# A change to a kernel

A Trainium2 kernel in raw Bass. Each change is traced through the code before it is run; then its result is given, and at the end why.

## The inputs

From the reference program:

~~~python
D_MODEL = 1024
BATCH = 1
SEQ = 512
DEPTH = 2
DEC_BATCH = 8
DEC_SEQ = 8
PAST_LEN = 2048
PAGE_SIZE = 128
N_MIXERS = 2
N_MLA_LAYERS = (DEPTH + 1) // 2
N_GLA_LAYERS = DEPTH // 2
D_FF = 2816
FFN_RESID = 0.5
EPS = 1e-6
MLA_HEADS = 8
MLA_Q_LORA = 384
MLA_KV_LORA = 256
MLA_NOPE = 128
MLA_ROPE = 64
MLA_V = 128
MLA_SCALE = (MLA_NOPE + MLA_ROPE) ** -0.5
ROPE_THETA = 10000.0
Q_BLOCK = 128
GLA_HEADS = 4
GLA_DK = D_MODEL // 2 // GLA_HEADS
GLA_DV = D_MODEL // GLA_HEADS
GLA_GATE_RANK = 16
GLA_GATE_NORM = 16.0
GLA_CHUNK = 64
kernel_name = 'hybrid_mla_gla_macaron_step'
_drawn_inputs = setup_inputs
def setup_inputs(seed: int = 0) -> dict:
    key = jax.random.key(seed)
    ks = jax.random.split(key, 24)
    n_pages = PAST_LEN // PAGE_SIZE
    n_pool = (DEC_BATCH * n_pages * 5) // 4
    def w(k, shape, fan_in):
        return jax.random.normal(k, shape, jnp.float32) * fan_in ** -0.5
    def gain(k, shape):
        return 1.0 + 0.02 * jax.random.normal(k, shape, jnp.float32)
    return {
        'x_prompt': jax.random.normal(ks[0], (BATCH, SEQ, D_MODEL), jnp.float32),
        'x_sample': jax.random.normal(ks[1], (DEC_BATCH, DEC_SEQ, D_MODEL), jnp.float32),
        'cache_ckv': jax.random.normal(ks[2], (N_MLA_LAYERS, n_pool, PAGE_SIZE, MLA_KV_LORA), jnp.float32),
        'cache_kpe': jax.random.normal(ks[3], (N_MLA_LAYERS, n_pool, PAGE_SIZE, MLA_ROPE), jnp.float32),
        'state_gla': 0.5 * jax.random.normal(ks[4], (N_GLA_LAYERS, DEC_BATCH, GLA_HEADS, GLA_DK, GLA_DV), jnp.float32),
        'page_table': jax.random.permutation(ks[5], n_pool)[:DEC_BATCH * n_pages].reshape(DEC_BATCH, n_pages).astype(jnp.int32),
        'norm_g': gain(ks[6], (DEPTH, 6, D_MODEL)),
        'ffn_w_in': w(ks[7], (DEPTH, 2, D_MODEL, 2 * D_FF), D_MODEL),
        'ffn_w_out': w(ks[8], (DEPTH, 2, D_FF, D_MODEL), D_FF),
        'mla_w_down': w(ks[9], (N_MLA_LAYERS, D_MODEL, MLA_Q_LORA + MLA_KV_LORA + MLA_ROPE), D_MODEL),
        'mla_g_q': gain(ks[10], (N_MLA_LAYERS, MLA_Q_LORA)),
        'mla_w_uq': w(ks[11], (N_MLA_LAYERS, MLA_Q_LORA, MLA_HEADS * (MLA_NOPE + MLA_ROPE)), MLA_Q_LORA),
        'mla_g_kv': gain(ks[12], (N_MLA_LAYERS, MLA_KV_LORA)),
        'mla_w_uk': w(ks[13], (N_MLA_LAYERS, MLA_KV_LORA, MLA_HEADS, MLA_NOPE), MLA_KV_LORA),
        'mla_w_uv': w(ks[14], (N_MLA_LAYERS, MLA_KV_LORA, MLA_HEADS, MLA_V), MLA_KV_LORA),
        'mla_w_o': w(ks[15], (N_MLA_LAYERS, MLA_HEADS * MLA_V, D_MODEL), MLA_HEADS * MLA_V),
        'gla_w_in': w(ks[16], (N_GLA_LAYERS, D_MODEL, 2 * GLA_HEADS * GLA_DK + 2 * GLA_HEADS * GLA_DV), D_MODEL),
        'gla_w_gk1': w(ks[17], (N_GLA_LAYERS, D_MODEL, GLA_GATE_RANK), D_MODEL),
        'gla_w_gk2': w(ks[18], (N_GLA_LAYERS, GLA_GATE_RANK, GLA_HEADS * GLA_DK), GLA_GATE_RANK),
        'gla_b_gk': 0.1 * jax.random.normal(ks[19], (N_GLA_LAYERS, GLA_HEADS * GLA_DK), jnp.float32),
        'gla_g_norm': gain(ks[20], (N_GLA_LAYERS, GLA_DV)),
        'gla_w_o': w(ks[21], (N_GLA_LAYERS, GLA_HEADS * GLA_DV, D_MODEL), GLA_HEADS * GLA_DV),
    }
def setup_inputs(seed=0):
    import zlib
    import numpy as np
    out = dict(_drawn_inputs(seed))
    spreads = {}
    factors = {'mla_g_q': 2.794, 'gla_g_norm': 5.458}
    for name, (base, spread) in spreads.items():
        noise = np.random.default_rng([zlib.crc32(name.encode()), seed]).standard_normal(out[name].shape)
        drawn = base * np.exp(spread * noise) if base else spread * noise
        out[name] = __import__('jax').numpy.asarray(drawn.astype(out[name].dtype))
    for name, factor in factors.items():
        out[name] = (out[name] * factor).astype(out[name].dtype)
    return out
~~~

## The kernel

This version passes the check below. Parts that the changes do not touch are left out, as marked.

~~~python
from contextlib import ExitStack
import numpy as np
import concourse.bass as bass
from concourse import mybir
F32 = mybir.dt.float32
F32R = mybir.dt.float32r
ALU = mybir.AluOpType
ACT = mybir.ActivationFunctionType
AX = mybir.AxisListType
P = 128
D_MODEL, SEQ, DEC_BATCH, DEC_SEQ = 1024, 512, 8, 8
D_FF = 2816
EPS = 1e-6
FFN_RESID = 0.5
DT = D_MODEL // P
FT = D_FF // P
TOK = SEQ + DEC_BATCH * DEC_SEQ
HALF = TOK // 2
SLOTS = 3
SLOT_W = 8 * P
OUT_SPLIT = (8, 7, 7)
RING = 6
HEADS, NOPE, ROPE, VD = 8, 128, 64, 128
Q_LORA, KV_LORA = 384, 256
QT, KT = Q_LORA // P, KV_LORA // P
N_POOL, PAGE, PAST = 160, 128, 2048
PAGES = PAST // PAGE
MLA_SCALE = (NOPE + ROPE) ** -0.5
NEW = DEC_BATCH * DEC_SEQ
QR = HEADS * DEC_SEQ
QB = SEQ // P
ATT = HEADS * QB
MLA_IN = QT + KT + 1
MLA_BLOCKS = MLA_IN + HEADS + 2 + 2 + DT
MLA_UNITS = 2 * MLA_IN + 4 + 4 * HEADS + HEADS + 2 * QB + KT + 2 * DT
LOOK = 4
S_BANK = (0, 1, 6, 7)
PAIRS = DEC_BATCH // 2
GROUPS = PAGES // 4
SP_PAGES = 2
KEYS = 4 * PAGE
GH, DK, DV = 4, 128, 256
GATE_RANK, GATE_NORM = 16, 16.0
GATE_ONE = 32
GLA_IN = 1 + 2 * GH + 2 * DT
TT = 5
GLA_BLOCKS = GLA_IN + DT
LEVELS = 7
GLA_UNITS = 2 * GLA_IN + 4 * TT + TT + GH * (LEVELS + 1 + 4) + 2 * GH + 2 * DT
GLA_STORES = 1
STAGES = ["ffn", "mla", "ffn", "ffn", "gla", "ffn"]
PRE_GAIN = [0, 2, 4, 6, 8, 10]
POST_GAIN = [1, 3, 5, 7, 9, 11]
def hybrid_step(nc, io, stages=STAGES):
    pre_gain = PRE_GAIN
    post_gain = [None] + POST_GAIN
    with ExitStack() as ctx:
        def sem(name):
            return ctx.enter_context(nc.semaphore(name))
        at = [(nc.sbuf_base + 63) // 64 * 64]
        def sb(name, shape, dt=F32, offset=None):
            if offset is None:
                offset = at[0]
                at[0] += (int(np.prod(shape[1:])) * 4 + 31) // 32 * 32
            return nc.alloc_sbuf_tensor_at(name, shape, dt, offset=offset)
        psum = ctx.enter_context(nc.psum_tensor("psum", [P, 8, 512], F32))
# ... lines 67 to 74 left out
        raw = [sb(f"raw{i}", [P, SLOT_W]) for i in range(SLOTS)]
        w_hi = [sb(f"w_hi{i}", [P, SLOT_W], F32R) for i in range(SLOTS)]
        w_lo = [sb(f"w_lo{i}", [P, SLOT_W], F32R) for i in range(SLOTS)]
# ... lines 78 to 86 left out
        ident = sb("ident", [P, P])
# ... lines 88 to 124 left out
        C_W = PAGES * (KV_LORA + ROPE) * 4
# ... lines 126 to 159 left out
        SS = 6
# ... lines 161 to 166 left out
        masked_s = sb("masked_s", [NEW, 2, NEW], offset=work_at + 8 * SEQ)
        zmin = sb("zmin", [P, TT, GH * DK], offset=g_at + 24 * W4)
        lmask = sb("lmask", [P, LEVELS + 1, P], offset=tail_at)
        tri = sb("tri", [P, P + NEW], offset=tail_at + (LEVELS + 1) * P * 4)
        gc_at = tail_at + (LEVELS + 1) * P * 4 + (P + NEW) * 4
        glast = sb("glast", [P, GH, QB + DEC_BATCH], offset=gc_at)
        g_norm = sb("g_norm", [P, DV // P + DEC_BATCH], offset=gc_at + 192)
        eps_v = sb("eps_v", [P, 1], offset=gc_at + 192 + 64)
        assert gc_at + 192 + 96 <= nc.sbuf_usable_end, (gc_at, nc.sbuf_usable_end)
        s_h_in, s_const, s_gain = sem("s_h_in"), sem("s_const"), sem("s_gain")
        s_raw = [sem(f"s_raw{i}") for i in range(SLOTS)]
        s_hi, s_lo = sem("s_hi"), sem("s_lo")
        s_used = sem("s_used")
        s_unit, s_evicted = sem("s_unit"), sem("s_evicted")
        s_silu, s_gu, s_guhi, s_gulo = sem("s_silu"), sem("s_gu"), sem("s_guhi"), sem("s_gulo")
        s_sq, s_acc = sem("s_sq"), sem("s_acc")
        s_stat, s_root = sem("s_stat"), sem("s_root")
        s_rst, s_rpre = sem("s_rst"), sem("s_rpre")
        s_yn, s_hnew = sem("s_yn"), sem("s_hnew")
        s_xhi, s_xlo = sem("s_xhi"), sem("s_xlo")
        s_hsq, s_hacc = sem("s_hsq"), sem("s_hacc")
        s_out = sem("s_out")
        s_mla_c, s_ukt, s_uvf = sem("s_mla_c"), sem("s_ukt"), sem("s_uvf")
# ... lines 190 to 215 left out
        H = [slice(0, HALF), slice(HALF, TOK)]
        FB, FO = 2 * FT, DT * len(OUT_SPLIT)
        n_st = len(stages)
# ... lines 219 to 225 left out
        def pair_unit(j, hf):
            return 2 * hf + j if j < 2 else 2 * j + hf
        M_SUM = 2 * MLA_IN
        M_Q = M_SUM + 4
        M_K = M_Q + 4 * HEADS
        M_V = M_K + HEADS
        M_L = M_V + 2 * QB
        M_O = M_L + KT
# ... lines 234 to 253 left out
        for kind, _, _ in g_plan:
            g_unit.append(u)
            u += 2 if kind == "in" else 1
        G_SUM = u
        G_O = G_SUM + 2 * GH
        assert G_O + 2 * DT == GLA_UNITS, (G_O + 2 * DT, GLA_UNITS)
        gla_used = [3, 4] + [u + 2 for (kind, _, _), u in zip(g_plan, g_unit) if kind == "in"]
        N_X = GH * LEVELS
# ... lines 262 to 265 left out
        def x_of(i):
            return i // LEVELS, i % LEVELS
        def halves(tile, lv):
            b = P >> (lv + 1)
            n = TOK if lv >= 4 else SEQ
            v = tile[:, 0:n].rearrange("p (j c) -> p j c", c=2 * b)
            return v[:, :, 0:b], v[:, :, b:2 * b], v[:, :, b - 1:b].to_broadcast([P, n // (2 * b), b])
        def rows_of(t):
            return P if t < QB else NEW
        def load_pages(eng, u0, landed, lo, hi):
            eng.wait_ge(s_table, 16)
            eng.wait_ge(s_o, HEADS)
            eng.wait_ge(s_evicted, u0 + M_O)
            eng.wait_ge(s_qpes, HEADS)
            for b in range(DEC_BATCH):
                if b >= SLOTS:
                    eng.wait_ge(s_pv, b - SLOTS + 1)
                for g in range(GROUPS):
                    with eng.Fori(lo, hi) as i:
                        page = eng.value_load(table[0:1, bass.ds(PAGES * b + 4 * g + i, 1)], min_val=0,
                                              max_val=N_POOL - 1)
                        eng.dma_start(cache[b % SLOTS][:, 4 * g + i, :],
                                      io["cache"][page]).then_inc(landed[b % SLOTS][g], 16)
        blk = ctx.enter_context(nc.Block())
        @blk.sync
        def _(sp):
            sp.dma_start(h[:, :, H[0]], io["x_t"][:, :, H[0]]).then_inc(s_h_in, 16)
            sp.dma_start(gains[:, :], io["gains"]).then_inc(s_const, 16)
            def load(n, src, slot, width):
                if not (isinstance(n, int) and n < SLOTS):
                    sp.wait_ge(s_lo, n - (SLOTS - 1))
                sp.dma_start(raw[slot][:, 0:width], src).then_inc(s_raw[slot], 16)
            def ffn(st):
                b0, f = first_block[st], ffn_no[st]
                w_in, w_out = io["ffn_in"], io["ffn_out"]
                for j in range(2):
                    load(b0 + j, w_in[f, j], (b0 + j) % SLOTS, SLOT_W)
                    if st == 0 and j == 0:
                        sp.dma_start(h[:, :, H[1]], io["x_t"][:, :, H[1]]).then_inc(s_h_in, 16)
                with sp.Fori(0, (FB - 2) // 6) as i:
                    for j in range(6):
                        load(b0 + 2 + 6 * i + j, w_in[f, 2 + 6 * i + j], (b0 + 2 + j) % SLOTS, SLOT_W)
                b1 = b0 + FB
                with sp.Fori(0, DT) as m:
                    k0 = 0
                    for c, nk in enumerate(OUT_SPLIT):
                        load(b1 + 3 * m + c, w_out[f, m, :, k0 * P:(k0 + nk) * P], (b1 + c) % SLOTS, nk * P)
                        k0 += nk
            def mla(st):
                n0, u0 = first_block[st], first_unit[st]
                srcs = [io["mla_down"][j] for j in range(MLA_IN)] + [io["mla_uq"][j] for j in range(HEADS)]
                srcs += [io["mla_uk"][j] for j in range(2)] + [io["mla_uv"][j] for j in range(2)]
                srcs += [io["mla_wo"][m] for m in range(DT)]
                def load_n(j):
                    load(n0 + j, srcs[j], (n0 + j) % SLOTS, srcs[j].shape[1])
                for j in range(MLA_IN):
                    load_n(j)
                sp.dma_start(rope_tab[:, :], io["rope_tab"]).then_inc(s_mla_c, 16)
                sp.dma_start(mask[:, :], io["mask"]).then_inc(s_mla_c, 16)
                sp.dma_start(mla_g[:, :], io["mla_g"]).then_inc(s_mla_c, 16)
                sp.dma_start(table[:, :], io["page_table"]).then_inc(s_table, 16)
                for j in range(MLA_IN, MLA_IN + HEADS):
                    load_n(j)
                sp.wait_ge(s_evicted, u0 + M_SUM + 4)
                sp.dma_start(uk_t[:, :, :], io["mla_uk_t"]).then_inc(s_ukt, 16)
                sp.wait_ge(s_ckv, KT)
                sp.dma_start(io["ckv_t"], ckv[:, :, :]).then_inc(s_out, 16)
                sp.wait_ge(s_kpe, 1)
                sp.dma_start(io["kpe_t"], kpe[:, :]).then_inc(s_out, 16)
                for j in range(MLA_IN + HEADS, MLA_IN + HEADS + 4 + SLOTS):
                    load_n(j)
                load_pages(sp, u0, s_cache, 0, SP_PAGES)
                sp.wait_ge(s_score, GROUPS * DEC_BATCH)
                sp.dma_start(uv_f[:, :, :], io["mla_uv_f"]).then_inc(s_uvf, 16)
                for j in range(MLA_BLOCKS - DT + SLOTS, MLA_BLOCKS):
                    load_n(j)
            def gla(st):
                n0 = first_block[st]
                sp.wait_ge(s_lo, n0)
                for dst, name in ((lmask, "lmask"), (tri, "tri"), (g_norm, "g_norm")):
                    sp.dma_start(dst[:, :] if name != "lmask" else dst[:, :, :], io[name]).then_inc(g_const, 16)
                def load_n(j):
                    src = io["gla_in"][j] if j < GLA_IN else io["gla_wo"][j - GLA_IN]
                    load(n0 + j, src, (n0 + j) % SLOTS, SLOT_W)
                for j in range(4):
                    load_n(j)
                sp.wait_ge(s_rpre, 2 * st + 2)
                sp.dma_start(gk2[:, :], io["gk2"]).then_inc(g_const, 16)
                for j in range(4, GLA_IN + SLOTS):
                    load_n(j)
                sp.wait_ge(g_att, GH * LEVELS)
                sp.wait_ge(g_att_s, 3 * GH)
                for b in range(SS):
                    sp.dma_start(st_s[b][:, :, :], io["state_gla"][b]).then_inc(g_load[b], 16)
                sp.wait_ge(g_se, GH * QB)
                sp.dma_start(io["state_p"], state[0][:, :, :]).then_inc(s_out, 16)
                for b in range(DEC_BATCH):
                    sp.wait_ge(g_sne, 2 * (b + 1))
                    sp.dma_start(io["state_s"][b], st_s[b % SS][:, :, :]).then_inc(g_store[b % SS], 16)
                    if b + SS < DEC_BATCH:
                        sp.wait_ge(g_store[b % SS], 16)
                        sp.dma_start(st_s[b % SS][:, :, :], io["state_gla"][b + SS]).then_inc(g_load[b % SS], 16)
                for i in range(SS):
                    sp.wait_ge(g_store[i], 32 if i + SS < DEC_BATCH else 16)
                for j in range(GLA_IN + SLOTS, GLA_BLOCKS):
                    load_n(j)
            sp.dma_start(ident[:, :], io["ident"]).then_inc(s_const, 16)
            for st, kind in enumerate(stages):
                {"ffn": ffn, "mla": mla, "gla": gla}[kind](st)
            sp.wait_ge(s_hnew, 2 * DT * n_st)
            sp.dma_start(io["y_t"], h[:, :, :]).then_inc(s_out, 16)
            sp.wait_ge(s_out, 16 * (1 + 2 * stages.count("mla") + GLA_STORES * stages.count("gla")))
        @blk.scalar
        def _(act):
            def split_hi(slot, landed, used=None):
                act.wait_ge(s_raw[slot], landed)
                if used is not None:
                    act.wait_ge(*used)
                act.activation(w_hi[slot][:, :], raw[slot][:, :], ACT.Copy).then_inc(s_hi, 1)
            def landed(n):
                return 16 * (n // SLOTS + 1)
            def root(count, dst, hf):
                act.wait_ge(s_stat, count)
                act.activation(dst, bank[6 + hf][:, 0:HALF], ACT.Sqrt, bias=eps_d[:, 0:1]).then_inc(s_root, 1)
            def chain(b, hf, ks=range(DT)):
                for k in ks:
                    c = 2 * DT * b + DT * hf + k
                    if b == 0:
                        act.wait_ge(s_h_in, 16 * (hf + 1))
                        act.wait_ge(s_gain, 2)
                    else:
                        act.wait_ge(s_hnew, c - 2 * DT + 1)
                    gk = pre_gain[b] * DT + k
                    act.activation(x_hi[:, k, H[hf]], h[:, k, H[hf]], ACT.Identity,
                                   scale=gain_s[:, gk:gk + 1]).then_inc(s_xhi, 1)
                    if c >= 2:
                        act.wait_ge(s_hacc, c - 1)
                    act.activation(sqp[:, c % 2, :], h[:, k, H[hf]], ACT.Square).then_inc(s_hsq, 1)
            def roots_pre(st):
                root(stat_pre[st] + 1, r_pre[:, H[0]], 0)
                root(stat_pre[st] + 2, r_pre[:, H[1]], 1)
            def silu(u, hf):
                act.wait_ge(s_evicted, u + 1)
                act.activation(work[:, hf, :], work[:, hf, :], ACT.Silu).then_inc(s_silu, 1)
            def gate_hi(n, i, hf):
                act.wait_ge(s_gu, n + 1)
                act.activation(gu_hi[:, i, H[hf]], work[:, 2 + hf, :], ACT.Copy).then_inc(s_guhi, 1)
            def square(y, m, hf, ev, acc_n=None):
                act.wait_ge(s_evicted, ev)
                if acc_n is not None:
                    act.wait_ge(s_acc, acc_n)
                act.activation(work[:, hf, :], y[:, m, H[hf]], ACT.Square).then_inc(s_sq, 1)
# ... lines 418 to 436 left out
                def split_out(m, c):
                    n = n0 + c + 2
                    used = (s_unit, v0 + 2 * m) if c == 0 else (s_used, 2 * DT * f + 2 * m + c)
                    split_hi(n % SLOTS, landed(n) + 16 * m, used)
# ... lines 441 to 460 left out
            def mix_out(st, n0, v0):
                with act.Fori(0, 2) as i:
                    for m in range(3):
                        n = n0 + m + 2
                        split_hi(n % SLOTS, landed(n) + 16 * i, (s_unit, v0 + 2 * m + 6 * i))
                        for hf in range(2):
                            square(y_mix, m + 3 * i, hf, v0 + 2 * m + hf + 1 + 6 * i)
                a0, b = 2 * DT * st, st + 1
                n = n0 + DT
                split_hi(n % SLOTS, landed(n), (s_unit, v0 + 12))
                square(y_mix, 6, 0, v0 + 13)
                square(y_mix, 7, 0, v0 + 14, a0 + 13)
                root(stat_post[b] + 1, work[:, 2, :], 0)
                chain(b, 0, range(0, 4))
                split_hi((n + 1) % SLOTS, landed(n + 1), (s_unit, v0 + 15))
                chain(b, 0, range(4, 8))
                square(y_mix, 6, 1, v0 + 15)
                square(y_mix, 7, 1, v0 + 16, a0 + 15)
                root(stat_post[b] + 2, work[:, 3, :], 1)
                split_hi((n + 2) % SLOTS, landed(n + 2), (s_unit, v0 + 16))
                chain(b, 1)
            def mla(st):
                n0, u0 = first_block[st], first_unit[st]
                def split_n(j):
                    split_hi((n0 + j) % SLOTS, landed(n0 + j), (s_unit, u0 + mla_used[j - 3]))
# ... lines 486 to 505 left out
                def out_hi(hd):
                    act.wait_ge(s_o, hd + 1)
                    act.activation(x_hi[:, hd, 0:SEQ], bank[4 + hd % 2], ACT.Copy).then_inc(s_ohi, 1)
# ... lines 509 to 533 left out
                def pages(x):
                    for j in (1, 2):
                        act.wait_ge(s_tr, 3 * x + j + 1)
                        if x >= 2 and j == 1:
                            act.wait_ge(s_score, x - 1)
                        r = P if j == 1 else ROPE
                        act.activation(c_t[x % 2][0:r, j, :], bank[4 + j][0:r, :], ACT.Copy).then_inc(s_cta, 1)
# ... lines 541 to 563 left out
                mix_out(st, n0 + MLA_BLOCKS - DT, u0 + M_O)
            def gla(st):
                n0, u0 = first_block[st], first_unit[st]
                def split_n(j):
                    split_hi((n0 + j) % SLOTS, landed(n0 + j), (s_unit, u0 + gla_used[j - 3]))
                def level_exp(i):
                    if i < N_X:
                        hd, lv = x_of(i)
                        n = TOK if lv >= 4 else SEQ
                        act.wait_ge(g_dif, 2 * (i + 1))
                        act.activation(xl[i % 3][:, 0:n], xl[i % 3][:, 0:n], ACT.Exp).then_inc(g_exp, 1)
# ... lines 575 to 619 left out
                        u = u0 + G_SUM + 2 * hd + hf
                        act.wait_ge(s_unit, u + 1)
                        act.activation(o_r[:, hd, H[hf]], bank[u % RING][:, 0:HALF], ACT.Sqrt,
                                       bias=eps_v[:, 0:1]).then_inc(g_root, 1)
                for m in range(DT):
                    act.wait_ge(g_og, m + 1)
                    act.activation(x_hi[:, m, :], o_t[:, m, :], ACT.Copy).then_inc(g_ohi, 1)
                mix_out(st, n0 + GLA_IN, u0 + G_O)
            split_hi(0, 16)
            split_hi(1, 16)
            chain(0, 0)
            split_hi(2, 16)
            chain(0, 1)
            for st, kind in enumerate(stages):
                {"ffn": ffn, "mla": mla, "gla": gla}[kind](st)
        @blk.gpsimd
        def _(pool):
            def split_lo(slot, n1):
                pool.wait_ge(s_hi, n1)
                pool.tensor_tensor(w_lo[slot][:, :], raw[slot][:, :], w_hi[slot][:, :].bitcast(F32),
                                   ALU.subtract).then_inc(s_lo, 1)
            def low(n):
                split_lo(n % SLOTS, n + 1)
            def hacc(b, hf, ks=range(DT)):
                for k in ks:
                    c = 2 * DT * b + DT * hf + k
                    pool.wait_ge(s_hsq, c + 1)
                    if k == 0:
                        if b > 0:
                            pool.wait_ge(s_rst, 2 * (b - 1) + hf + 1)
                        pool.tensor_copy(acc[:, H[hf]], sqp[:, c % 2, :]).then_inc(s_hacc, 1)
                    else:
                        pool.wait_ge(s_hacc, c)
                        pool.tensor_tensor(acc[:, H[hf]], acc[:, H[hf]], sqp[:, c % 2, :], ALU.add).then_inc(s_hacc, 1)
            def ffn(st):
                b0 = first_block[st]
# ... lines 656 to 673 left out
            def mix_out(st, n0):
                with pool.Fori(0, 2) as i:
                    for m in range(3):
                        split_lo((n0 + m + 2) % SLOTS, n0 + m + 3 + 3 * i)
                low(n0 + DT)
                hacc(st + 1, 0, range(0, 4))
                low(n0 + DT + 1)
                hacc(st + 1, 0, range(4, 8))
                low(n0 + DT + 2)
                hacc(st + 1, 1)
            def mla(st):
                n0 = first_block[st]
                for j in range(3, MLA_BLOCKS - DT + 2):
                    low(n0 + j)
                load_pages(pool, first_unit[st], s_cache_p, SP_PAGES, 4)
                mix_out(st, n0 + MLA_BLOCKS - DT)
            def gla(st):
                n0 = first_block[st]
                def k_mul(i):
                    if i < N_X:
                        hd, lv = x_of(i)
                        pool.wait_ge(g_exp, i + 1)
                        first = halves(xl[i % 3], lv)[0]
                        pool.tensor_tensor(first, first, halves(qk[:, GH + hd, :], lv)[0], ALU.mult).then_inc(g_xk, 1)
                low(n0 + 3)
                xi = n_a = n_s = 0
                for (kind, a, c), u in zip(g_plan, g_unit):
# ... lines 701 to 705 left out
                    if kind == "lev":
# ... lines 707 to 709 left out
                        if c > 0:
                            pool.wait_ge(s_evicted, first_unit[st] + u + 1)
                            if c > 1:
                                pool.wait_ge(g_att, n_a)
                            pool.tensor_tensor(att_p[:, a, :], att_p[:, a, :], masked[:, n_a % 2, :], ALU.add).then_inc(g_att, 1)
                            n_a += 1
                    if kind == "levs" and c > 4:
                        pool.wait_ge(s_evicted, first_unit[st] + u + 1)
                        if c > 5:
                            pool.wait_ge(g_att_s, n_s)
                        pool.tensor_tensor(att_s[:, a, :], att_s[:, a, :], masked_s[:, n_s % 2, :], ALU.add).then_inc(g_att_s, 1)
                        n_s += 1
                pool.wait_ge(s_evicted, first_unit[st] + G_SUM)
                for hd in range(GH):
                    for b in range(DEC_BATCH):
                        last = pool.tensor_scalar(k_own[:, hd, b, :], kd_t[0:NEW, QB, hd * DK:(hd + 1) * DK],
                                                  g_norm[0:NEW, DV // P + b:DV // P + b + 1], None, ALU.mult)
                    last.then_inc(g_own, 1)
                mix_out(st, n0 + GLA_IN)
            low(0)
            low(1)
            hacc(0, 0)
            low(2)
            hacc(0, 1)
            for st, kind in enumerate(stages):
                {"ffn": ffn, "mla": mla, "gla": gla}[kind](st)
        @blk.vector
        def _(dve):
            dve.memset(ones[:, :], 1.0)
            dve.memset(eps_d[:, :], EPS * D_MODEL)
            dve.memset(eps_q[:, :], EPS * Q_LORA)
            dve.memset(eps_kv[:, :], EPS * KV_LORA)
            dve.memset(one_c[:, :], 1.0)
            dve.wait_ge(s_const, 32)
            dve.tensor_scalar(gain_s[:, :], gains[:, :], float(D_MODEL) ** 0.5, None, ALU.mult).then_inc(s_gain, 1)
            dve.wait_ge(s_gain, 1)
            for r in (1, 5, 7, 11):
                sl = slice(r * DT, (r + 1) * DT)
                last = dve.tensor_scalar(gain_s[:, sl], gain_s[:, sl], FFN_RESID, None, ALU.mult)
            last.then_inc(s_gain, 1)
            def x_low(b, hf, k):
                dve.wait_ge(s_xhi, 2 * DT * b + DT * hf + k + 1)
                gk = pre_gain[b] * DT + k
                dve.scalar_tensor_tensor(out=x_lo[:, k, H[hf]], in0=h[:, k, H[hf]], scalar=gain_s[:, gk:gk + 1],
                                         in1=x_hi[:, k, H[hf]].bitcast(F32), op0=ALU.mult,
                                         op1=ALU.subtract).then_inc(s_xlo, 1)
            def post(b, hf, y):
                rst = work[:, 2 + hf, :]
# ... lines 758 to 760 left out
                for k in range(DT + 2):
# ... lines 762 to 765 left out
                    if 1 <= k <= DT:
                        dve.wait_ge(s_yn, 2 * DT * (b - 1) + DT * hf + k)
                        dve.tensor_tensor(h[:, k - 1, H[hf]], h[:, k - 1, H[hf]], y[:, k - 1, H[hf]],
                                          ALU.add).then_inc(s_hnew, 1)
                    if k >= 2 and b < n_st:
                        x_low(b, hf, k - 2)
            def evict(u, dst, hf, bk, r=P):
                dve.wait_ge(s_unit, u + 1)
                dve.tensor_tensor(dst, bank[bk][0:r, 0:HALF], r_pre[0:r, H[hf]], ALU.mult).then_inc(s_evicted, 1)
            def r_ready(b, hf):
                dve.wait_ge(s_root, stat_pre[b] + hf + 1)
                dve.reciprocal(r_pre[:, H[hf]], r_pre[:, H[hf]]).then_inc(s_rpre, 1)
                dve.wait_ge(s_rpre, 2 * b + hf + 1)
            def out_unit(st, y, m, hf, u, bk, sq_n, acc_n):
                dve.wait_ge(s_unit, u + 1)
                dve.tensor_copy(y[:, m, H[hf]], bank[bk][:, 0:HALF]).then_inc(s_evicted, 1)
                dve.wait_ge(s_sq, sq_n)
                if acc_n is None:
                    dve.tensor_copy(acc[:, H[hf]], work[:, hf, :]).then_inc(s_acc, 1)
                else:
                    dve.wait_ge(s_acc, acc_n)
                    dve.tensor_tensor(acc[:, H[hf]], acc[:, H[hf]], work[:, hf, :], ALU.add).then_inc(s_acc, 1)
            def gate_up(q, hf, ev):
                dve.wait_ge(s_silu, q + 1)
                dve.wait_ge(s_evicted, ev)
                dve.tensor_tensor(work[:, 2 + hf, :], work[:, hf, :], work[:, 2 + hf, :], ALU.mult).then_inc(s_gu, 1)
            def gate_low(q, hf, pi):
                dve.wait_ge(s_guhi, q + 1)
                dve.tensor_tensor(gu_lo[:, pi, H[hf]], work[:, 2 + hf, :], gu_hi[:, pi, H[hf]].bitcast(F32),
                                  ALU.subtract).then_inc(s_gulo, 1)
            def ffn(st):
                u0, f = first_unit[st], ffn_no[st]
# ... lines 798 to 830 left out
            def mix_out(st, v0):
                a0 = 2 * DT * st
                for hf in range(2):
                    out_unit(st, y_mix, 0, hf, v0 + hf, (v0 + hf) % RING, a0 + hf + 1, None)
                for m in range(1, 6):
                    for hf in range(2):
                        n = 2 * m + hf
                        out_unit(st, y_mix, m, hf, v0 + n, (v0 + n) % RING, a0 + n + 1, a0 + n - 1)
                for hf in range(2):
                    for j in range(2):
                        n = 12 + 2 * hf + j
                        before = a0 + n if j else a0 + 11 + hf
                        out_unit(st, y_mix, 6 + j, hf, v0 + n, (v0 + n) % RING, a0 + n + 1, before)
                    post(st + 1, hf, y_mix)
            def mla(st):
                u0 = first_unit[st]
                for hf in range(2):
                    r_ready(st, hf)
                    for j in range(2):
                        u = u0 + pair_unit(j, hf)
                        evict(u, down[:, j, H[hf]], hf, u % RING)
                for j in range(2, MLA_IN):
                    for hf in range(2):
                        u = u0 + pair_unit(j, hf)
                        evict(u, down[:, j, H[hf]], hf, u % RING)
                dve.wait_ge(s_mla_c, 48)
                dve.wait_ge(s_evicted, u0 + 2 * MLA_IN)
                t_k = [work[0:ROPE, 2 * i:2 * i + 2, :].rearrange("p a b -> p (a b)") for i in range(2)]
                dve.tensor_tensor(t_k[0], down[0:ROPE, MLA_IN - 1, :], rope_tab[0:ROPE, :], ALU.mult).then_inc(s_rt, 1)
                dve.tensor_tensor(t_k[1], down[ROPE:P, MLA_IN - 1, :], rope_tab[ROPE:P, :], ALU.mult).then_inc(s_rt, 1)
                dve.tensor_scalar(mla_g[:, 0:QT], mla_g[:, 0:QT], float(Q_LORA) ** 0.5, None, ALU.mult).then_inc(s_mg, 1)
                dve.tensor_scalar(mla_g[:, QT:], mla_g[:, QT:], float(KV_LORA) ** 0.5, None, ALU.mult).then_inc(s_mg, 1)
                dve.wait_ge(s_rt, 2)
                dve.tensor_tensor(kpe[:, :], t_k[0], t_k[1], ALU.add).then_inc(s_kpe, 1)
                for j in range(2):
# ... lines 866 to 877 left out
                for j in range(QT):
                    dve.wait_ge(s_cqhi, j + 1)
                    dve.tensor_tensor(cq_lo[:, j, :], down[:, j, :], cq_hi[:, j, :].bitcast(F32),
                                      ALU.subtract).then_inc(s_cqlo, 1)
                for j in range(KT):
                    dve.wait_ge(s_kvhi, j + 1)
                    dve.tensor_tensor(kv_lo[:, j, :], ckv[:, j, :], kv_hi[:, j, :].bitcast(F32),
                                      ALU.subtract).then_inc(s_kvlo, 1)
                r = 0
                for hd in range(HEADS):
# ... lines 888 to 927 left out
                def out_low(hd):
                    dve.wait_ge(s_ohi, hd + 1)
                    dve.tensor_tensor(x_lo[:, hd, 0:SEQ], bank[4 + hd % 2], x_hi[:, hd, 0:SEQ].bitcast(F32),
                                      ALU.subtract).then_inc(s_olo, 1)
                for w in range(ATT + 1):
                    if w < ATT:
# ... lines 934 to 954 left out
                def pages(x):
                    dve.wait_ge(s_tr, 3 * x + 1)
                    if x >= 2:
                        dve.wait_ge(s_score, x - 1)
                    dve.tensor_copy(c_t[x % 2][:, 0, :], bank[4]).then_inc(s_ctv, 1)
# ... lines 960 to 1008 left out
            def gla(st):
# ... lines 1010 to 1027 left out
                def level_dif(i):
                    if i < N_X:
                        hd, lv = x_of(i)
                        x1, x2, _ = halves(xl[i % 3], lv)
                        g1, g2, ref = halves(cum[:, hd, :], lv)
                        if i >= 3:
                            dve.wait_ge(s_unit, u0 + lev_unit[i - 3] + 1)
                        dve.tensor_tensor(x1, ref, g1, ALU.subtract).then_inc(g_dif, 1)
                        dve.tensor_tensor(x2, g2, ref, ALU.subtract).then_inc(g_dif, 1)
                def q_mul(i):
                    if i < N_X:
                        hd, lv = x_of(i)
                        dve.wait_ge(g_exp, i + 1)
                        second = halves(xl[i % 3], lv)[1]
                        dve.tensor_tensor(second, second, halves(qk[:, hd, :], lv)[1], ALU.mult).then_inc(g_xq, 1)
# ... lines 1043 to 1051 left out
                for (kind, a, c), un in zip(g_plan, g_unit):
# ... lines 1053 to 1068 left out
                    if kind == "gate" and a == TT - 1:
                        for t in range(TT):
# ... lines 1071 to 1073 left out
                            dve.tensor_tensor(gate[0:r, t, :], zmin[0:r, t, :], gate[0:r, t, :],
                                              ALU.subtract).then_inc(g_gate, 1)
                    if kind == "cum":
                        if a < GH:
# ... lines 1078 to 1081 left out
                    if kind == "in" and a == 9:
                        dve.wait_ge(s_evicted, u)
                        for hd in range(GH):
                            dve.wait_ge(g_eg, TT + hd + 1)
                            dve.tensor_tensor(qg[:, hd, :], qg[:, hd, :], qk[:, hd, :], ALU.mult).then_inc(g_qg, 1)
                            for lo, hi, n in ((0, SEQ, P), (SEQ, TOK, DEC_SEQ)):
                                g = cum[:, hd, lo:hi].rearrange("p (c t) -> p c t", t=n)
                                d = kd[:, hd, lo:hi].rearrange("p (c t) -> p c t", t=n)
                                ref = g[:, :, n - 1:n].to_broadcast([P, (hi - lo) // n, n])
                                dve.tensor_tensor(d, ref, g, ALU.subtract).then_inc(g_kdif, 1)
                        for hd in range(GH):
                            dve.wait_ge(g_kexp, hd + 1)
# ... lines 1094 to 1168 left out
                    dve.wait_ge(g_silu, m + 1)
                    dve.tensor_tensor(o_t[:, m, :], o_t[:, m, :], og[:, m, :], ALU.mult).then_inc(g_og, 1)
                for m in range(DT):
                    dve.wait_ge(g_ohi, m + 1)
                    dve.tensor_tensor(x_lo[:, m, :], o_t[:, m, :], x_hi[:, m, :].bitcast(F32),
                                      ALU.subtract).then_inc(g_olo, 1)
                for i in range(SS):
                    dve.wait_ge(g_store[i], 32 if i + SS < DEC_BATCH else 16)
                mix_out(st, u0 + G_O)
            for hf in range(2):
                for k in range(DT):
                    x_low(0, hf, k)
            for st, kind in enumerate(stages):
                {"ffn": ffn, "mla": mla, "gla": gla}[kind](st)
        @blk.tensor
        def _(pe):
            def three(out, w, x, start, stop):
                (wh, wl), (xh, xl) = w, x
                pe.matmul(out, wh, xh, start=start, stop=False)
                pe.matmul(out, wh, xl, start=False, stop=False)
                return pe.matmul(out, wl, xh, start=False, stop=stop)
            def weights(slot, c0, n=P):
                return w_hi[slot][:, c0:c0 + n], w_lo[slot][:, c0:c0 + n]
            def free(u):
                if not (isinstance(u, int) and u < RING):
                    pe.wait_ge(s_evicted, u - (RING - 1))
            def free_soon(u):
                pe.wait_ge(s_evicted, u - (RING - 3))
            def x_unit(bk, slot, hf, wait_x=None):
                for k in range(DT):
                    if wait_x is not None:
                        pe.wait_ge(s_xlo, wait_x + k + 1)
                    last = three(bank[bk][:, 0:HALF], weights(slot, k * P), (x_hi[:, k, H[hf]], x_lo[:, k, H[hf]]),
                                 k == 0, k == DT - 1)
                return last
            def stat(hf):
                pe.matmul(bank[6 + hf][:, 0:HALF], ones[:, :], acc[:, H[hf]], start=True, stop=True).then_inc(s_stat, 1)
            def in_pair(st):
                b0, u0 = first_block[st], first_unit[st]
                for hf in range(2):
                    for j in range(2):
                        u = u0 + 2 * hf + j
                        if hf == 0:
                            pe.wait_ge(s_lo, b0 + j + 1)
                        free(u)
                        last = x_unit(u % RING, (b0 + j) % SLOTS, hf, 2 * DT * st + DT * hf if j == 0 else None)
                        last.then_inc(s_unit, 1)
                    pe.wait_ge(s_hacc, 2 * DT * st + DT * (hf + 1))
                    stat(hf)
            def ffn(st):
                b0, u0, f = first_block[st], first_unit[st], ffn_no[st]
                in_pair(st)
                with pe.Fori(0, (FT - 1) // 3) as i:
                    for p in range(1, 4):
                        for g in range(2):
                            n = b0 + 2 * p + g
                            pe.wait_ge(s_lo, n + 1 + 6 * i)
                            for hf in range(2):
                                u = u0 + 4 * p + 2 * g + hf
# ... lines 1228 to 1231 left out
                def out_part(c, hf, slot, bk):
                    k0 = sum(OUT_SPLIT[:c])
                    for k in range(OUT_SPLIT[c]):
                        last = three(bank[bk][:, 0:HALF], weights(slot, k * P),
                                     (gu_hi[:, k0 + k, H[hf]], gu_lo[:, k0 + k, H[hf]]),
                                     c == 0 and k == 0, c == len(OUT_SPLIT) - 1 and k == OUT_SPLIT[c] - 1)
                    return last
                def out_tile(m, more):
                    for c in range(3):
                        n = n0 + 3 * m + c
                        pe.wait_ge(s_lo, n + 1 + 3 * more)
                        for hf in range(2):
                            u = v0 + 2 * m + hf
# ... lines 1245 to 1256 left out
                for hf in range(2):
                    free(v1 + hf)
                    for c in range(3):
                        if hf == 0:
                            pe.wait_ge(s_lo, n1 + c + 1)
                        last = out_part(c, hf, (n1 + c) % SLOTS, (v1 + hf) % RING)
                        if hf == 1:
# ... lines 1264 to 1273 left out
            def mix_out(st, n0, v0):
                for m in range(6):
                    pe.wait_ge(s_lo, n0 + m + 1)
                    for hf in range(2):
                        u = v0 + 2 * m + hf
                        free(u)
                        x_unit(u % RING, (n0 + m) % SLOTS, hf).then_inc(s_unit, 1)
                for hf in range(2):
                    for j in range(2):
                        u = v0 + 12 + 2 * hf + j
                        if hf == 0:
                            pe.wait_ge(s_lo, n0 + 6 + j + 1)
                        free(u)
                        x_unit(u % RING, (n0 + 6 + j) % SLOTS, hf).then_inc(s_unit, 1)
                        if hf == 1 and j == 0:
                            pe.wait_ge(s_acc, 2 * DT * st + 14)
                            pe.wait_ge(s_rpre, 2 * st + 2)
                            stat(0)
                pe.wait_ge(s_acc, 2 * DT * st + 16)
                stat(1)
            def mla(st):
                n0, u0 = first_block[st], first_unit[st]
                in_pair(st)
                for j in range(2, MLA_IN):
                    pe.wait_ge(s_lo, n0 + j + 1)
                    for hf in range(2):
                        u = u0 + pair_unit(j, hf)
                        free(u)
                        x_unit(u % RING, (n0 + j) % SLOTS, hf).then_inc(s_unit, 1)
                for lo, hi in ((0, QT), (QT, QT + KT)):
                    pe.wait_ge(s_dsq, hi)
                    for hf in range(2):
                        u = u0 + M_SUM + 2 * (lo > 0) + hf
# ... lines 1307 to 1352 left out
                def scores(w):
                    hd, i = w // QB, w % QB
                    n = (i + 1) * P
                    out = bank[S_BANK[w % LOOK]][:, 0:n]
                    if w >= LOOK:
                        pe.wait_ge(s_exp, w - LOOK + 1)
                    pe.matmul(out, qn[:, hd, i * P:n], kn[:, hd, 0:n], start=True, stop=False)
                    pe.matmul(out, qpe[:, hd, i * P:n], kpe[:, 0:n], start=False, stop=True).then_inc(s_s, 1)
                def head_out(hd):
                    pe.wait_ge(s_pt, QB * (hd + 1))
                    if hd >= 2:
                        pe.wait_ge(s_olo, hd - 1)
                    for kt in range(QB):
                        last = pe.matmul(bank[4 + hd % 2][:, kt * P:SEQ], vp[:, kt, hd * VD:(hd + 1) * VD],
                                         pt[hd % 2][:, kt, kt * P:SEQ], start=kt == 0, stop=kt == QB - 1)
                    last.then_inc(s_o, 1)
# ... lines 1369 to 1400 left out
                def group_scores(x):
                    b, g = x // GROUPS, x % GROUPS
                    e = slice(QR * (b % 2), QR * (b % 2) + QR)
                    pe.wait_ge(s_ctv, x + 1)
                    pe.wait_ge(s_cta, 2 * (x + 1))
                    if b >= 2:
                        pe.wait_ge(s_exps, (GROUPS + 1) * (b // 2))
                    out = psum[e, g, :]
                    for rt in range(KT):
                        pe.matmul(out, q_lat[:, rt, b, :], c_t[x % 2][:, rt, :], start=rt == 0, stop=False)
                    pe.matmul(out, q_pes[:, b, :], c_t[x % 2][0:ROPE, 2, :], start=False, stop=True).then_inc(s_score, 1)
                def new_scores(b):
                    e = slice(QR * (b % 2), QR * (b % 2) + QR)
                    new = slice(SEQ + DEC_SEQ * b, SEQ + DEC_SEQ * (b + 1))
                    if b >= 2:
                        pe.wait_ge(s_ole, b // 2)
                    for rt in range(KT):
                        pe.matmul(psum[e, 7, 0:DEC_SEQ], q_lat[:, rt, b, :], ckv[:, rt, new], start=rt == 0, stop=False)
                    pe.matmul(psum[e, 7, 0:DEC_SEQ], q_pes[:, b, :], kpe[:, new], start=False,
                              stop=True).then_inc(s_snew, 1)
# ... lines 1421 to 1592 left out
def rotary_tables():
    half = ROPE // 2
    inv = (10000.0 ** (-np.arange(half) / half)).astype(np.float32)
    pos = np.concatenate([np.arange(SEQ), np.tile(PAST + np.arange(DEC_SEQ), DEC_BATCH)]).astype(np.float32)
    ang = inv[:, None] * pos[None, :]
    cos, sin = np.cos(ang), np.sin(ang)
    return np.concatenate([cos, cos, -sin, sin]).astype(np.float32)
def causal_masks():
    q, k = np.arange(P)[:, None], np.arange(P)[None, :]
    t, j = np.arange(P)[:, None] % DEC_SEQ, np.arange(DEC_SEQ)[None, :]
    return np.concatenate([np.where(k <= q, 0.0, -1e30), np.where(j <= t, 0.0, -1e30)], 1).astype(np.float32)
def lay_out(a):
    def tiles(w, cols):
        k, n = w.shape
        return w.reshape(k // P, P, n // cols, cols).transpose(2, 1, 0, 3)
    def flat(t):
        return np.ascontiguousarray(t.reshape(t.shape[0], P, -1))
# ... lines 1610 to 1661 left out
OUTPUTS = {"state_p": (P, GH, DV), "state_s": (DEC_BATCH, P, GH, DV), "y_t": (P, DT, TOK), "ckv_t": (P, KT, TOK), "kpe_t": (ROPE, TOK)}
def kernel(**inputs):
# ... lines 1664 to 1667 left out
    io = {k: nc.dram_tensor(k, v.shape, mybir.dt.from_np(v.dtype), kind="ExternalInput").ap() for k, v in arrays.items()}
    for name, shape in OUTPUTS.items():
        io[name] = nc.dram_tensor(name, shape, F32, kind="ExternalOutput").ap()
    hybrid_step(nc, io)
    got = _run(nc, [arrays], core_ids=[0]).results[0]
    def by_token(t):
        return t.transpose(1, 0, 2).reshape(-1, TOK).T
# ... lines 1675 to 1686 left out
~~~

## The check

Each version is built for the chip and then run in the instruction-level simulator with its race detector on. The run must end, and the outputs must be finite and agree with the reference within bounds. A version can fail by a data race, a semaphore race, a deadlock, NaN or inf, wrong values, a read of memory that it has not written, or a refusal by the build. The simulator fills memory that was never written with NaN and refuses most reads of bytes that still belong to an earlier tile.

## Change 1, to the kernel above

~~~diff
--- before.py
+++ after.py
@@ -34,6 +34,7 @@
 MLA_BLOCKS = MLA_IN + HEADS + 2 + 2 + DT
 MLA_UNITS = 2 * MLA_IN + 4 + 4 * HEADS + HEADS + 2 * QB + KT + 2 * DT
 LOOK = 4
+IN_PIECES = ((0, 2), (2, 4), (4, 8))
 S_BANK = (0, 1, 6, 7)
 PAIRS = DEC_BATCH // 2
 GROUPS = PAGES // 4
@@ -173,7 +174,8 @@
         g_norm = sb("g_norm", [P, DV // P + DEC_BATCH], offset=gc_at + 192)
         eps_v = sb("eps_v", [P, 1], offset=gc_at + 192 + 64)
         assert gc_at + 192 + 96 <= nc.sbuf_usable_end, (gc_at, nc.sbuf_usable_end)
-        s_h_in, s_const, s_gain = sem("s_h_in"), sem("s_const"), sem("s_gain")
+        s_h_in = [[sem(f"s_h_in{hf}_{i}") for i in range(len(IN_PIECES))] for hf in range(2)]
+        s_const, s_gain = sem("s_const"), sem("s_gain")
         s_raw = [sem(f"s_raw{i}") for i in range(SLOTS)]
         s_hi, s_lo = sem("s_hi"), sem("s_lo")
         s_used = sem("s_used")
@@ -289,7 +291,9 @@
         blk = ctx.enter_context(nc.Block())
         @blk.sync
         def _(sp):
-            sp.dma_start(h[:, :, H[0]], io["x_t"][:, :, H[0]]).then_inc(s_h_in, 16)
+            def load_x(hf, i):
+                lo, hi = IN_PIECES[i]
+                sp.dma_start(h[:, lo:hi, H[hf]], io["x_t"][:, lo:hi, H[hf]]).then_inc(s_h_in[hf][i], 16)
             sp.dma_start(gains[:, :], io["gains"]).then_inc(s_const, 16)
             def load(n, src, slot, width):
                 if not (isinstance(n, int) and n < SLOTS):
@@ -301,7 +305,11 @@
                 for j in range(2):
                     load(b0 + j, w_in[f, j], (b0 + j) % SLOTS, SLOT_W)
                     if st == 0 and j == 0:
-                        sp.dma_start(h[:, :, H[1]], io["x_t"][:, :, H[1]]).then_inc(s_h_in, 16)
+                        for i in range(len(IN_PIECES)):
+                            load_x(0, i)
+                    if st == 0 and j == 1:
+                        for i in range(len(IN_PIECES)):
+                            load_x(1, i)
                 with sp.Fori(0, (FB - 2) // 6) as i:
                     for j in range(6):
                         load(b0 + 2 + 6 * i + j, w_in[f, 2 + 6 * i + j], (b0 + 2 + j) % SLOTS, SLOT_W)
@@ -320,6 +328,7 @@
                     load(n0 + j, srcs[j], (n0 + j) % SLOTS, srcs[j].shape[1])
                 for j in range(MLA_IN):
                     load_n(j)
+                sp.dma_start(ident[:, :], io["ident"]).then_inc(s_mla_c, 16)
                 sp.dma_start(rope_tab[:, :], io["rope_tab"]).then_inc(s_mla_c, 16)
                 sp.dma_start(mask[:, :], io["mask"]).then_inc(s_mla_c, 16)
                 sp.dma_start(mla_g[:, :], io["mla_g"]).then_inc(s_mla_c, 16)
@@ -369,12 +378,12 @@
                     sp.wait_ge(g_store[i], 32 if i + SS < DEC_BATCH else 16)
                 for j in range(GLA_IN + SLOTS, GLA_BLOCKS):
                     load_n(j)
-            sp.dma_start(ident[:, :], io["ident"]).then_inc(s_const, 16)
             for st, kind in enumerate(stages):
                 {"ffn": ffn, "mla": mla, "gla": gla}[kind](st)
-            sp.wait_ge(s_hnew, 2 * DT * n_st)
-            sp.dma_start(io["y_t"], h[:, :, :]).then_inc(s_out, 16)
-            sp.wait_ge(s_out, 16 * (1 + 2 * stages.count("mla") + GLA_STORES * stages.count("gla")))
+            for hf, lo, hi in ((0, 0, 8), (1, 0, 4), (1, 4, 7), (1, 7, 8)):
+                sp.wait_ge(s_hnew, 2 * DT * (n_st - 1) + DT * hf + hi)
+                sp.dma_start(io["y_t"][:, lo:hi, H[hf]], h[:, lo:hi, H[hf]]).then_inc(s_out, 16)
+            sp.wait_ge(s_out, 16 * (4 + 2 * stages.count("mla") + GLA_STORES * stages.count("gla")))
         @blk.scalar
         def _(act):
             def split_hi(slot, landed, used=None):
@@ -391,7 +400,9 @@
                 for k in ks:
                     c = 2 * DT * b + DT * hf + k
                     if b == 0:
-                        act.wait_ge(s_h_in, 16 * (hf + 1))
+                        for i, (lo, hi) in enumerate(IN_PIECES):
+                            if k == lo:
+                                act.wait_ge(s_h_in[hf][i], 16)
                         act.wait_ge(s_gain, 2)
                     else:
                         act.wait_ge(s_hnew, c - 2 * DT + 1)
@@ -626,8 +637,9 @@
                     act.activation(x_hi[:, m, :], o_t[:, m, :], ACT.Copy).then_inc(g_ohi, 1)
                 mix_out(st, n0 + GLA_IN, u0 + G_O)
             split_hi(0, 16)
+            chain(0, 0, range(0, 4))
             split_hi(1, 16)
-            chain(0, 0)
+            chain(0, 0, range(4, 8))
             split_hi(2, 16)
             chain(0, 1)
             for st, kind in enumerate(stages):
@@ -726,7 +738,7 @@
                                                   g_norm[0:NEW, DV // P + b:DV // P + b + 1], None, ALU.mult)
                     last.then_inc(g_own, 1)
                 mix_out(st, n0 + GLA_IN)
-            low(0)
+            pool.wait_ge(s_lo, 1)
             low(1)
             hacc(0, 0)
             low(2)
@@ -740,7 +752,7 @@
             dve.memset(eps_q[:, :], EPS * Q_LORA)
             dve.memset(eps_kv[:, :], EPS * KV_LORA)
             dve.memset(one_c[:, :], 1.0)
-            dve.wait_ge(s_const, 32)
+            dve.wait_ge(s_const, 16)
             dve.tensor_scalar(gain_s[:, :], gains[:, :], float(D_MODEL) ** 0.5, None, ALU.mult).then_inc(s_gain, 1)
             dve.wait_ge(s_gain, 1)
             for r in (1, 5, 7, 11):
@@ -853,7 +865,7 @@
                     for hf in range(2):
                         u = u0 + pair_unit(j, hf)
                         evict(u, down[:, j, H[hf]], hf, u % RING)
-                dve.wait_ge(s_mla_c, 48)
+                dve.wait_ge(s_mla_c, 64)
                 dve.wait_ge(s_evicted, u0 + 2 * MLA_IN)
                 t_k = [work[0:ROPE, 2 * i:2 * i + 2, :].rearrange("p a b -> p (a b)") for i in range(2)]
                 dve.tensor_tensor(t_k[0], down[0:ROPE, MLA_IN - 1, :], rope_tab[0:ROPE, :], ALU.mult).then_inc(s_rt, 1)
@@ -1175,6 +1187,8 @@
                 for i in range(SS):
                     dve.wait_ge(g_store[i], 32 if i + SS < DEC_BATCH else 16)
                 mix_out(st, u0 + G_O)
+            dve.wait_ge(s_hi, 1)
+            dve.tensor_tensor(w_lo[0][:, :], raw[0][:, :], w_hi[0][:, :].bitcast(F32), ALU.subtract).then_inc(s_lo, 1)
             for hf in range(2):
                 for k in range(DT):
                     x_low(0, hf, k)
~~~

### Trace

1. The hunks, in diff order:
   - `IN_PIECES = ((0, 2), (2, 4), (4, 8))`: new constant, cuts the 8 k-tiles of `h`.
   - `s_h_in`: one semaphore becomes a 2 x 3 table.
   - sync: `load_x(hf, i)` replaces the whole-half load of `h[:, :, H[0]]`; `gains` is now the first DMA.
   - sync `ffn`: after block 0, three pieces of half 0; after block 1, three pieces of half 1.
   - sync `mla`: the `ident` load moves here, on `s_mla_c`.
   - sync tail: the early `ident` load goes; `y_t` leaves in four DMAs, and `s_out` expects 4 in place of 1.
   - scalar `chain`: for `b == 0` the waits go per piece.
   - scalar start: `chain(0, 0)` is cut in two around `split_hi(1, 16)`.
   - gpsimd start: `low(0)` becomes `pool.wait_ge(s_lo, 1)`.
   - vector: `s_const` wait 32 to 16; `s_mla_c` wait 48 to 64.
   - vector start: one `tensor_tensor` writes `w_lo[0]`, increments `s_lo`.

2. Input pieces. The DMAs write `h[:, 0:2]`, `h[:, 2:4]` and `h[:, 4:8]` for each half, 16 each on their own semaphore. In `chain(0, hf)` the wait comes at `k == lo`: k=0 waits piece 0, k=2 piece 1, k=4 piece 2. k=1, k=3 and k=5 to 7 follow on the same engine after their piece's wait. The split ranges 0..3 and 4..7 still hit every `lo`. One DMA per semaphore means that 16 says all data has landed. All six DMAs are issued in `ffn(0)` before the Fori, since stage 0 is "ffn", and none of them waits on anything: `load` skips its wait for int n < 3. Vector's `x_low(0, ...)` reads `h` after `s_xhi`, so it inherits the arrival. Closed.

3. Constants. `s_const` now gets 16 from `gains` alone in the printed lines, and `dve.wait_ge(s_const, 16)` is the full count. `ident` goes to `s_mla_c`, which reaches 4 x 16 = 64; vector waits 64. With fewer than 64, mixed DMA completions could fill a count, so any other waiter would have to use 64 too. Which waits the tensor engine does before its transposes with `ident` lies in left-out lines of `mla`; that stays undecided.

4. Output. `post(b, ...)` for b = 6 counts `s_hnew` up to 2*8*5 + 8*hf + k. The new waits are 80+8 = 88, 80+8+4 = 92, 95 and 96. Half 0 completes at 88, and half 1 tiles 0..3 at 92, 4..6 at 95, 7 at 96. Each DMA reads only tiles already final. `s_out` totals 4 + 2 + 1 = 7 completions, 112; it is waited only at the full total. Closed.

5. Two producers for `s_lo`. Vector increments it to 1 after `dve.wait_ge(s_hi, 1)`. Gpsimd's first increment is in `low(1)`, behind `pool.wait_ge(s_lo, 1)`, so values 1 and 2 each have one source. The new `tensor_tensor` reads `raw[0]` and `w_hi[0]`; `s_hi` = 1 comes from `split_hi(0, 16)`, which itself waited for `s_raw[0]`. Output `w_lo[0]` is SBUF, the same shape and types as gpsimd used. The refill of slot 0 is block 3, which waits `s_lo` >= 3 - 2 = 1, after both reads of `raw[0]`. Closed as a race question.

6. The scalar start, by hand. The new order is `split_hi(0)`, `chain(0, 0, range(0, 4))`, `split_hi(1)`, `chain(0, 0, range(4, 8))`, `split_hi(2)`, `chain(0, 1)`.
   - `split_hi(0)`: `s_hi` = 1.
   - k=0, c=0: `x_hi` tile 0, `s_xhi` = 1; no `s_hacc` wait; square into `sqp[:, 0]`, `s_hsq` = 1.
   - k=1, c=1: `s_xhi` = 2; square into `sqp[:, 1]`, `s_hsq` = 2.
   - k=2, c=2: `s_xhi` = 3; then `if c >= 2: act.wait_ge(s_hacc, c - 1)`, so scalar waits for `s_hacc` >= 1.
   
   `split_hi(1)` stands behind k=3, so `s_hi` is still 1 here.

7. Who raises `s_hacc` to 1? The `tensor_copy` of `hacc(0, 0)` on gpsimd, k = 0. Its own wait, `pool.wait_ge(s_hsq, 1)`, is met. What stands before it on gpsimd? First `pool.wait_ge(s_lo, 1)`, which vector meets through `s_hi` = 1. Then `low(1)`, that is `split_lo(1, 2)`, whose first line is `pool.wait_ge(s_hi, n1)` with n1 = 2. `s_hi` is 1, and its next increment is `split_hi(1)` on scalar.

8. Is that a closed cycle? Scalar at k=2 waits `s_hacc` >= 1. That increment is behind `low(1)` on gpsimd. `low(1)` waits `s_hi` >= 2. That increment is in `split_hi(1)`, behind k=2 on scalar. Each engine takes its own stream in order; the Trainium skill's PSUM page states that the scalar and gpsimd queues are strict FIFO, and the sequencer waits sit in the same streams, so neither can step past its wait.

9. Can another producer break it? `s_hi` increments appear in scalar's `split_hi` only. For `s_hacc`, vector would have to supply it. Vector at that time has done the `w_lo[0]` subtract and runs `x_low(0, 0, k)`: k=0..2 pass with `s_xhi` = 3, k=3 waits `s_xhi` >= 4, which scalar never reaches. All left-out vector code for the stages is called after those `x_low` loops. The tensor engine increments neither at the start: its first `x_unit` on block 0 needs `s_xlo` of tile 3 to go on, and `stat(0)` needs `s_hacc` >= 8. Sync stops in its Fori once block 4 needs `s_lo` >= 2, and its increments do not concern these semaphores. Gpsimd's `ffn` comes after `hacc(0, 1)`. Nothing left out can run earlier.

10. Did the earlier order avoid it? With `split_hi(0)`, `split_hi(1)`, then `chain(0, 0)`, `s_hi` reached 2 before any `s_hacc` wait. Gpsimd then passed `low(1)` and entered `hacc(0, 0)` while scalar was in its chain. `split_hi(2)` comes after `chain(0, 0)` while `low(2)` comes after `hacc(0, 0)`, so that pairing is matched in both versions. The move of four chain steps ahead of `split_hi(1)`, without a matching move of part of `hacc(0, 0)` ahead of `low(1)`, makes the mismatch. The two-slot `sqp` ring gives room for only two of those four steps.

11. Weighing. The cycle of steps 6 to 9 is met on every schedule, within the first few instructions, and involves printed lines only. The `ident` wait of step 3 is open, but lies in stage 1, which is never reached. No value is written wrongly before the stop, and all new operands are legal by step 5. The forecast is that scalar, gpsimd, vector, tensor and sync all come to rest in stage 0, with scalar at `s_hacc` >= 1 and gpsimd at `s_hi` >= 2: a deadlock.

Verdict before the run: it deadlocks (chance of passing: 2 in 100).

### Result

The version deadlocked.

~~~text
DeadlockException: Deadlock detected!
simulate(): machine quiescent with 58 timeline(s) still parked — deadlock:
  core 0 I-1919: parked on SemWait { wait: SyncWait { sync_type: semaphore, id: 131, ant_name: Some("s_hacc"), wait_mode: sem_ge_imm, wait_value: Some(1), wait_reg: None }, receive_overhead_ns: 8 }
  core 0 I-19416: parked on SemWait { wait: SyncWait { sync_type: semaphore, id: 112, ant_name: Some("s_lo"), wait_mode: sem_ge_reg, wait_value: None, wait_reg: Some("SP_tmp_173") }, receive_overhead_ns: 0 }
  core 0 I-4121: parked on SemWait { wait: SyncWait { sync_type: semaphore, id: 111, ant_name: Some("s_hi"), wait_mode: sem_ge_imm, wait_value: Some(2), wait_reg: None }, receive_overhead_ns: 35 }
  core 0 I-6125: parked on SemWait { wait: SyncWait { sync_type: semaphore, id: 128, ant_name: Some("s_xhi"), wait_mode: sem_ge_imm, wait_value: Some(4), wait_reg: None }, receive_overhead_ns: 7 }
[cut]
~~~

## Trying a fix

Steps 6 to 8 found this cycle: I-1919 is scalar at `s_hacc` 1, I-4121 gpsimd at `s_hi` 2, with the message cut afterwards. The repair must supply the first squares' sums before `low(1)`; splitting `hacc(0, 0)` does so and keeps scalar's early chain.

~~~diff
--- before.py
+++ after.py
@@ -740,6 +740,7 @@
                 mix_out(st, n0 + GLA_IN)
             pool.wait_ge(s_lo, 1)
+            hacc(0, 0, range(0, 4))
             low(1)
-            hacc(0, 0)
+            hacc(0, 0, range(4, 8))
             low(2)
             hacc(0, 1)
~~~

Gpsimd now raises `s_hacc` to 4 before it asks for `s_hi` 2, so scalar finishes four tiles and reaches `split_hi(1)`; the later halves and `low(2)` match too. Counts and their order stay unchanged. The remaining risk is a fault that the deadlock hid, above all a left-out wait for `ident` or on `s_mla_c`. Vector's full wait for 64 likely covers the transposes, so a pass is expected. Chance of passing: 88 in 100.

The patched version passed the check.

The run confirms the cure in the simulator; the patched version was not run on a chip. The scalar and vector hunks stay whole. "must supply" is too strong: cutting scalar's `chain` after k=1, with `split_hi(1, 16)` next, breaks the cycle too, but takes back half of the early chain. The forecast's "likely" about 64 guesses at left-out lines, and the pass does not show which wait guards `ident`.

## Why change 1 failed

A wait is met only if its increment does not stand behind that same wait. The rule comes from the code's waits plus the Trainium skill's PSUM page, which calls these queues strict FIFO. Before the change, `split_hi(1, 16)` preceded every `s_hacc` wait. A chip would hang too: the skill's page on debugging hangs lists unsatisfiable semaphore waits as a cause. The failing version was not run on a chip.

The trace in hindsight. The forecast was right, and steps 6 to 9 decided it. One phrase is false, in step 11: "all come to rest in stage 0". Scalar, gpsimd and vector stop in their start-up code, before their `for st, kind in enumerate(stages)` loops; only sync and tensor are inside `ffn(0)`. Step 3 left the waits before the `ident` reads open, as those lines are left out; the patched version keeps that move and passes, so the simulator settles it there. The same pass supports the closings of steps 2, 4 and 5 in the simulator.

To carry over. When one engine's start-up order is interleaved anew, walk it beside the engine that consumes its output: a chain through a two-slot buffer can run only two steps ahead, so a longer chain needs all but the last two of the consumer's matching accumulations ahead of any wait on work placed after the chain. Here the first two of `hacc(0, 0)` before `low(1)` would be enough.
